# A change to a kernel

A Trainium2 kernel in raw Bass for eight cores. Each change is traced through the code before it is run; then its result is given, and at the end why.

## The inputs

From the reference program:

~~~python
D_MODEL = 1024
BATCH = 16
SEQ = 2048
DEPTH = 1
MEM_LEN = 256
A_HEADS = 8
A_HEAD_DIM = 64
A_WIDTH = A_HEADS * A_HEAD_DIM
MOBA_BLOCK = 256
MOBA_TOPK = 3
Q_BLOCK = 128
G_HEADS = 4
G_WIDTH = D_MODEL - A_WIDTH
G_HEAD_V = G_WIDTH // G_HEADS
G_KEY_WIDTH = G_WIDTH // 2
G_HEAD_K = G_KEY_WIDTH // G_HEADS
G_GATE_RANK = 16
G_GATE_NORM = 16.0
G_CHUNK = 64
MIX_WIDTH = A_WIDTH + G_WIDTH
IN_SPLITS = (A_WIDTH, A_WIDTH, A_WIDTH, G_KEY_WIDTH, G_KEY_WIDTH, G_WIDTH, G_GATE_RANK, G_WIDTH)
IN_COLS = 3 * A_WIDTH + 2 * G_KEY_WIDTH + G_WIDTH + G_GATE_RANK + G_WIDTH
X_HEADS = 4
X_HEAD_DIM = D_MODEL // X_HEADS
D_FF = 4 * D_MODEL
RP_BUCKETS = 32
RP_MAX_DIST = 128
EPS = 1e-6
def setup_inputs(seed: int = 0) -> dict:
    key = jax.random.key(seed)
    ks = jax.random.split(key, 20)
    def nrm(k, shape, scale):
        return jax.random.normal(k, shape, jnp.float32) * scale
    def gain(k, shape):
        return 1.0 + 0.05 * jax.random.normal(k, shape, jnp.float32)
    L = DEPTH
    return {
        "x": nrm(ks[0], (BATCH, SEQ, D_MODEL), 1.0),
        "mem": nrm(ks[1], (BATCH, MEM_LEN, D_MODEL), 1.0),
        "rp_table": nrm(ks[2], (RP_BUCKETS, A_HEADS), 0.5),
        "norm_mix": gain(ks[3], (L, D_MODEL)),
        "w_in": nrm(ks[4], (L, D_MODEL, IN_COLS), D_MODEL ** -0.5),
        "w_gate_up": nrm(ks[5], (L, G_GATE_RANK, G_KEY_WIDTH), G_GATE_RANK ** -0.5),
        "b_gate": nrm(ks[6], (L, G_KEY_WIDTH), 0.1),
        "g_norm": gain(ks[7], (L, G_HEAD_V)),
        "w_out": nrm(ks[8], (L, MIX_WIDTH, D_MODEL), MIX_WIDTH ** -0.5),
        "norm_xattn": gain(ks[9], (L, D_MODEL)),
        "norm_mem": gain(ks[10], (L, D_MODEL)),
        "w_xq": nrm(ks[11], (L, D_MODEL, D_MODEL), D_MODEL ** -0.5),
        "w_xkv": nrm(ks[12], (L, D_MODEL, 2 * D_MODEL), D_MODEL ** -0.5),
        "w_xo": nrm(ks[13], (L, D_MODEL, D_MODEL), D_MODEL ** -0.5),
        "norm_mlp": gain(ks[14], (L, D_MODEL)),
        "w_up": nrm(ks[15], (L, D_MODEL, D_FF), D_MODEL ** -0.5),
        "w_down": nrm(ks[16], (L, D_FF, D_MODEL), D_FF ** -0.5),
        "norm_final": gain(ks[17], (D_MODEL,)),
    }
~~~

## The kernel

This version passes the check below. Parts that the changes do not touch are left out, as marked.

~~~python
import math
from contextlib import ExitStack
from dataclasses import dataclass
import numpy as np
import concourse.bass as bass
import concourse.mybir as mybir
from concourse.bass_utils import run_bass_kernel_spmd
F32 = mybir.dt.float32
BF16 = mybir.dt.bfloat16
AF = mybir.ActivationFunctionType
ALU = mybir.AluOpType
AXL = mybir.AxisListType
D = 1024
MEM = 256
IN_COLS = 3088
DFF = 4096
EPS = 1e-6
NCORES = 8
NT = 16
NG = 4
G = 512
TT = 4
HA, HC = 0, 1
@dataclass
class Job:
# ... lines 26 to 29 left out
    t: int = 0
    c: int = 0
    h: int = 0
    b: int = 0
    free: tuple = ()
    w: int = -1
    keep: bool = False
    src: str = ""
    dst: int = 0
    col: int = 0
    at: int = 0
    xn: int = 0
class Plan:
    def __init__(self):
        self.jobs = []
        self.count = {}
        self.bank_free = {b: () for b in range(8)}
        self.freed_at = {b: b - 8 for b in range(8)}
        self.slabs = []
        self.slab_end = {}
        self.fresh = set()
        self.known = {}
        self.uses = {}
        self.x_loads = 0
        self.x_last = 0
    def n_of(self, kind):
        return self.count.get(kind, 0)
    def add(self, kind, bank=None, frees=None, w=-1, **kw):
        n = self.n_of(kind)
        self.count[kind] = n + 1
        j = Job(kind, n, w=w, **kw)
        if bank is not None:
            j.b = bank
            j.free = self.bank_free[bank]
            assert j.free is not None, (kind, n, bank)
            self.bank_free[bank] = None
            if frees is not None:
                self.release(bank, *[(name, n + 1) for name in frees])
        if w >= 0:
            self.slab_end[w] = (kind + ".pe", n + 1)
            if w in self.fresh:
                self.fresh.discard(w)
                j.keep = True
        self.jobs.append(j)
        return j
    def release(self, bank, *events):
        self.bank_free[bank] = tuple(events)
        self.freed_at[bank] = len(self.jobs)
    def pool(self):
        return min((b for b in range(6) if self.bank_free[b] is not None), key=lambda b: self.freed_at[b])
    def slab(self, name, c0):
        n = len(self.slabs)
        key = (name, c0)
        uses = self.uses.get(key, 0)
        self.uses[key] = uses + 1
        if name == "w_xkv":
            self.slabs.append((key, -1, False))
            return n
        row = self.known.setdefault(key, len(self.known))
        at = row % 2 + (1 if name == "w_in" else 0)
        self.slabs.append((key, row if uses > at else -1, uses == at))
        if uses == at:
            self.fresh.add(n)
        return n
class Filler:
    def __init__(self, att, na, lin, nl, total):
        self.att, self.lin = att, lin
        self.na, self.nl = na, nl
        self.total = total
        self.da = self.dl = 0
        self.sa = self.sl = 0.0
        self.busy = False
    def slot(self, wa, wl):
        self.sa += wa
        self.sl += wl
        if self.total is None:
            return
        while self.dl < self.nl and self.dl < self.nl * self.sl / (0.95 * self.total[1]) - 1e-9:
            self.busy = next(self.lin)
            self.dl += 1
        while self.da < self.na and self.da < self.na * self.sa / (0.98 * self.total[0]) - 1e-9:
            next(self.att)
            self.da += 1
    def settle(self):
        while self.busy:
            self.busy = next(self.lin)
            self.dl += 1
    def end_attention(self):
        for _ in self.att:
            pass
        self.da = self.na
    def end(self):
        self.end_attention()
        for _ in self.lin:
            pass
        self.dl = self.nl
        self.busy = False
        return self.sa, self.sl
def make_plan(nseq):
    first = arrange(nseq, {})
    return arrange(nseq, first.totals)
def arrange(nseq, totals):
    P = Plan()
    P.totals = {}
    ngrp = nseq * NG
    def norm1(src, s, g, t):
        j = P.add("norm1", src=src, s=s, g=g, t=t)
        if src in ("op", "xo"):
            j.at = P.n_of(src)
        elif src != "first":
            P.x_loads += 1
            j.at = 16 * P.x_loads
            j.xn = P.x_last
            P.x_last = j.n + 1
        return j
    def norm2(gain, dst, t):
        P.add("norm2", bank=P.pool(), frees=("norm2.dve",), c=gain, dst=dst, col=t * 128)
    def project_qkv(i, slot):
        s, g = divmod(i, NG)
        a = dict(s=s, g=g)
        hn = P.n_of("norm2")
        w = P.slab("w_in", 0)
        for cb in range(4):
            P.add("qp", bank=P.pool(), frees=("qp.act", "qp.dve"), w=w, c=cb, xn=hn, **a)
            slot(0, 1)
            if cb == 1:
                yield
        w = P.slab("w_in", 512)
        for cb in range(4):
            P.add("kp", bank=P.pool(), frees=("kp.act", "kp.dve"), w=w, c=cb, **a)
            slot(0, 1)
        w = P.slab("w_in", 1024)
        for t in range(4):
            P.add("vp", bank=P.pool(), frees=("vp.act",), w=w, t=t, **a)
            if g >= 2 and t == 1:
                j = P.add("gate", bank=P.pool(), **a)
                P.release(j.b, ("gm.dve", 2 * j.n + 2))
            slot(0, 1)
        yield
        if g >= 2:
            P.add("mt", bank=P.pool(), frees=("mt.act",), **a)
    def project_rest(i, between, slot):
        s, g = divmod(i, NG)
        a = dict(s=s, g=g)
        P.add("lr", bank=P.pool(), frees=("lr.act",), **a)
        w = P.slab("w_in", 1536)
        for cb in range(4):
            P.add("gp", bank=P.pool(), w=w, c=cb, **a)
            P.release(P.jobs[-1].b, ("gp.act" if cb < 2 else "gp.dve", 2 * i + cb % 2 + 1))
            between()
            slot()
        w = P.slab("w_in", 2048)
        for t in range(4):
            P.add("vg", bank=P.pool(), w=w, t=t, **a)
            P.release(P.jobs[-1].b, ("vg.act" if t % 2 == 0 else "vg.dve", 2 * i + t // 2 + 1))
            between()
            slot()
        w = P.slab("w_in", 2576)
        for cb in range(4):
            P.add("rp", bank=P.pool(), frees=("rp.act",), w=w, c=cb, **a)
# ... lines 190 to 195 left out
        def score(idx):
            h, kt = iters[idx]
            i0 = kt - 4 * g
            c = max(0, i0) * 128
            b = P.pool()
            P.add("qk", bank=b, h=h, t=kt, c=c, **a)
            j = P.add("ex", h=h, t=kt, c=c, b=b, col=i0, **a)
            if i0 >= -1:
                P.count["t5"] = P.n_of("t5") + 1
                j.at = P.n_of("t5")
            P.release(b, ("ex.act", j.n + 1))
        def head_out():
            if heads:
                h, last = heads.pop()
                P.add("ho", h=h, b=6 + h % 2, at=last, **a)
                P.release(6 + h % 2, ("ho.dve", P.n_of("ho")))
# ... lines 212 to 227 left out
    def linear(i, norms):
        s, g = divmod(i, NG)
        a = [dict(s=s, g=g, t=t) for t in range(4)]
        def gates(t):
            P.add("ga", bank=P.pool(), frees=("ga.act",), **a[t])
        def sums(t):
            P.add("gb", bank=P.pool(), frees=("gb.act",), **a[t])
# ... lines 235 to 238 left out
        for t in range(4):
# ... lines 240 to 253 left out
            P.add("gr", **a[t])
            P.add("gs", **a[t])
            yield False
            P.add("gn", b=ob, **a[t])
            P.release(ob, ("gn.dve", P.n_of("gn")))
            yield False
            P.add("gf", bank=P.pool(), frees=("gf.dve",), **a[t])
            if norms:
                norm1("x", (i + 1) // NG, (i + 1) % NG, t)
                yield True
                yield True
                norm2(0, HA, t)
            yield False
    def filler(i):
        norms = 0 < i < ngrp - 1
        if i >= ngrp:
            return Filler(iter(()), 0, iter(()), 0, totals.get(i))
        return Filler(attention(i), 8 * (4 * (i % NG) + 4) + 2, linear(i, norms), 2 + 4 * (9 if norms else 7), totals.get(i))
    def memory_kv(s, slot, between):
        hn = P.n_of("norm2")
        for c in range(4):
            w = P.slab("w_xkv", c * 512)
            if c < 2:
                for cb in range(4):
# ... lines 278 to 280 left out
                    slot(0.5, 0.5)
                    between(c * 4 + cb)
            else:
                for mt in range(2):
                    n = P.n_of("vx")
                    P.add("vx", bank=P.pool(), w=w, s=s, t=mt, c=c - 2)
                    P.release(P.jobs[-1].b, ("vx.act" if mt % 2 == 0 else "vx.dve", n // 2 + 1))
                    slot(1, 1)
    def cross(ci, slot, late):
        b = dict(s=ci // NG, g=ci % NG)
        w = P.slab("w_xq", 0)
        def xq(h):
            hn = P.n_of("norm2")
            for c2 in range(2):
                P.add("xq", bank=P.pool(), frees=("xq.act",), w=w, h=h, c=c2, xn=hn if h == 0 else 0, **b)
                slot(1, 1)
        if late:
            early = [P.add("xa", bank=P.pool(), w=w, c=c2, xn=P.n_of("norm2"), **b) for c2 in range(2)]
            norm2(1, HC, 3)
            for j in early:
                P.add("xq", w=w, c=j.c, b=j.b, xn=P.n_of("norm2"), col=384, **b)
                P.release(j.b, ("xq.act", P.n_of("xq")))
        else:
            xq(0)
        slot(0.5, 0)
        for h in range(4):
            for mt in range(2):
                P.add("xs", bank=P.pool(), frees=("xs.act",), h=h, c=mt, **b)
            if h + 1 < 4:
                if h + 1 == 2:
                    w = P.slab("w_xq", 512)
                xq(h + 1)
            else:
                slot(2, 1)
            P.add("xl", bank=P.pool(), frees=("xln.act",), h=h, **b)
            for c2 in range(2):
                P.add("xv", bank=P.pool(), frees=("xv.dve",), h=h, c=c2, **b)
            slot(1, 1)
    def residual(kind, ws, ci, gain):
        b = dict(s=ci // NG, g=ci % NG)
        for t in range(TT):
            for c in range(2):
                P.add(kind, bank=P.pool(), frees=(kind + ".dve",), w=ws[c], t=t, c=c, **b)
                if t == 3:
                    norm2(gain, HC, 1 + c)
                if c:
                    if t == 2:
                        norm2(gain, HC, 0)
                    norm1(kind, b["s"], b["g"], t)
                yield t
    def up(ci, q, slot):
        b = dict(s=ci // NG, g=ci % NG, h=q)
        hn = P.n_of("norm2")
        for c in range(2):
            w = P.slab("w_up", q * 1024 + c * 512)
            early = []
            if q == 0 and c == 0:
                for cb in range(3):
                    early.append(P.add("ua", bank=P.pool(), w=w, c=cb, xn=hn, **b))
                    slot(0, 0)
                norm2(2, HC, 3)
            for cb in range(4):
                if cb < len(early):
                    P.add("up", w=w, c=c * 4 + cb, b=early[cb].b, xn=hn + 1, col=384, **b)
                    P.release(early[cb].b, ("up.act", P.n_of("up")))
                    slot(1, 1)
                else:
                    P.add("up", bank=P.pool(), frees=("up.act",), w=w, c=c * 4 + cb, xn=P.n_of("norm2") if q == 0 and c == 0 else 0, **b)
                    slot(1, 1)
    def down(ci, q, slot):
        b = dict(s=ci // NG, g=ci % NG, h=q)
        for c in range(2):
            w = P.slab("w_down", (q, c))
            for t in range(TT):
                P.add("dn", bank=P.pool(), frees=("dn.dve",), w=w, c=c, t=t, **b)
                slot(1, 1)
                if q == 3 and c == 1 and t:
                    P.add("fin", s=b["s"], g=b["g"], t=t - 1)
    def last_fin(ci):
        P.add("fin", s=ci // NG, g=ci % NG, t=TT - 1)
        if ci + 1 < ngrp - 1:
            P.add("xload", s=(ci + 1) // NG, g=(ci + 1) % NG)
    def nothing(*_):
        pass
# ... lines 365 to 374 left out
    for i in range(ngrp + 1):
        ci = i - 1
# ... lines 377 to 385 left out
                P.totals[0] = f.end()
            for _ in steps:
                pass
        else:
            last_fin(i - 2)
        f = filler(i)
        waits = []
        if ci >= 0:
            ws = (P.slab("w_out", 0), P.slab("w_out", 512))
            for _ in residual("op", ws, ci, 1):
                pass
            waits = [3]
        else:
            for mt in range(2):
                norm2(3, HC, mt)
        def between():
            if waits:
                norm2(1, HC, waits.pop(0))
        if i < ngrp:
            project_rest(i, between, (lambda: f.slot(1, 0)) if ci < 0 else (lambda: f.slot(0.5, 0)))
        if i == ngrp - 1:
            for t in range(3):
                P.add("xpre", t=t, at=P.x_last)
        if ci < 0:
            def next_norm(k):
                if k % 2 == 1:
                    norm2(0, HA, k // 2)
                else:
                    norm1("x", 0, 1, k // 2)
            memory_kv(0, f.slot, next_norm)
            f.end_attention()
            continue
        cross(ci, f.slot, bool(waits))
        f.settle()
        ws = (P.slab("w_xo", 0), P.slab("w_xo", 512))
        for t in residual("xo", ws, ci, 2):
            f.slot(2 if t < 2 else 0, 0)
        kv = i < ngrp and i % NG == 0
        for q in range(4):
            if kv and q == 3:
                f.settle()
                for mt in range(2):
                    norm1("mem", i // NG, 0, mt)
                up(ci, q, lambda wa, wl: f.slot(wa, 0))
                for mt in range(2):
                    norm2(3, HC, mt)
            else:
                up(ci, q, f.slot)
# ... lines 434 to 436 left out
        P.totals[i] = f.end()
# ... lines 438 to 441 left out
def build(nseq=2, T=2048):
    P = make_plan(nseq)
    nc = bass.Bass("TRN2", target_bir_lowering=False)
    def dt(name, shape, dtype=F32, kind="ExternalInput"):
        return nc.dram_tensor(name, shape, dtype, kind=kind).ap()
# ... lines 447 to 465 left out
    def slab_view(name, c0):
        if name == "w_down":
            q, c = c0
            return w_down_d.rearrange("(q k p) n -> p q k n", k=8, p=128)[:, q, :, c * 512:(c + 1) * 512]
        return dram_w[name].rearrange("(k p) c -> p k c", p=128)[:, :, c0:c0 + 512]
    with ExitStack() as st:
        def sb(name, shape, dtype):
            return st.enter_context(nc.sbuf_tensor("sb_" + name, shape, dtype))
        S = {}
        for name in (
                "norm2.pe qp.pe kp.pe vp.pe gp.pe vg.pe lr.pe rp.pe gate.pe mt.pe qk.pe pv.pe ga.pe gb.pe gk.pe gc.pe gd.pe "
                "ge.pe gf.pe kx.pe vx.pe op.pe xq.pe xs.pe xl.pe xv.pe xo.pe up.pe dn.pe "
                "ssq.act lnv.act rstd.act qp.act kp.act vp.act gp.act vg.act lr.act ga.act sp.act rp.act mt.act "
                "ex.act hln.act ho.act gb.act gk.act gd.act gln.act gr.act gs.act kx.act vx.act xq.act xs.act xln.act xl.act "
                "up.act fsq.act fln.act fr.act "
                "const.dve t5c.dve start.dve xn.dve norm2.dve qp.dve kp.dve ks.dve gp.dve vg.dve gm.dve top.dve "
                "gate.dve t5.dve ho.dve gq.dve gc.dve gr.dve gn.dve ge.dve gf.dve kx.dve vx.dve op.dve xv.dve xo.dve up.dve "
                "dn.dve fin.dve "
                "cst blk aug wgl mask t5in gfin xt w0 w1 w2 k0 k1 k2 out0 out1 out2 out3 x1_0 x1_1 x1_2 x1_3").split():
            S[name] = st.enter_context(nc.semaphore(name.replace(".", "_")))
        cst = sb("cst", [128, 448], F32)
        ident_f = cst[:, 0:128]
        triU = cst[:, 128:256]
        causal = cst[:, 256:384]
        pbias = cst[:, 384:448]
        ident_b = sb("ident_b", [128, 128], BF16)
        ones_b = sb("ones_b", [128, 128], BF16)
        KTx = sb("KTx", [128, 8, T], BF16)
        VA = sb("VA", [128, NT, 4, 192], BF16)
# ... lines 495 to 497 left out
        gains = [vecs[:, 8 * i:8 * i + 8] for i in range(4)]
# ... lines 499 to 505 left out
        stat = sb("stat", [128, 48], F32)
        fstat = sb("fstat", [128, 12], F32)
        xt = sb("xt", [128, D], F32)
        xn = sb("xn", [128, 2, D], BF16)
        hAC = sb("hAC", [128, 2, 8, G], BF16)
# ... lines 511 to 515 left out
        QKG = sb("QKG", [128, 4, G], BF16)
        QGT, KGT = QKG[:, 0:2, :], QKG[:, 2:4, :]
# ... lines 518 to 521 left out
        PT = sb("PT", [128, 3, G], BF16)
# ... lines 523 to 543 left out
        vx = sb("vx", [128, 2, D], BF16)
# ... lines 545 to 548 left out
        pb = [st.enter_context(nc.psum_tensor("pbank%d" % i, [128, 512], F32)) for i in range(8)]
        pbh = [pb[i][:, :].bitcast(BF16) for i in range(8)]
        def pe_program(e):
            e.wait_ge(S["cst"], 32)
            e.wait_ge(S["const.dve"], 1)
            for j in P.jobs:
                for name, value in j.free:
                    e.wait_ge(S[name], value)
                bank = pb[j.b]
                wk = wsl[:, j.w % 3]
                gi = j.s * NG + j.g
                tsl = slice(j.t * 128, (j.t + 1) * 128)
                if j.w >= 0:
                    e.wait_ge(S["w%d" % (j.w % 3)], 16 * (j.w // 3 + 1))
                if j.kind == "norm2":
                    e.wait_ge(S["xn.dve"], j.n + 1)
                    for k in range(8):
                        i = e.transpose(pbh[j.b][:, k * 128:(k + 1) * 128], xn[:, j.n % 2, k * 128:(k + 1) * 128], ident_b[:])
                    i.then_inc(S["norm2.pe"], 1)
                elif j.kind in ("qp", "kp", "gp", "rp"):
                    if j.kind == "qp":
                        e.wait_ge(S["norm2.dve"], j.xn)
                    for k in range(8):
                        i = e.matmul(bank[:, :], wk[:, k, j.c * 128:(j.c + 1) * 128], hAC[:, HA, k, :], start=k == 0, stop=k == 7)
                    i.then_inc(S[j.kind + ".pe"], 1)
                elif j.kind in ("vp", "vg"):
                    for k in range(8):
                        i = e.matmul(bank[:, :], hAC[:, HA, k, tsl], wk[:, k, :], start=k == 0, stop=k == 7)
                    i.then_inc(S[j.kind + ".pe"], 1)
                elif j.kind == "lr":
                    if j.n == 0:
                        e.wait_ge(S["wgl"], 16)
                    for k in range(8):
                        i = e.matmul(bank[0:16, :], wglr[:, k, :], hAC[:, HA, k, :], start=k == 0, stop=k == 7)
                    i.then_inc(S["lr.pe"], 1)
                elif j.kind == "gate":
                    e.wait_ge(S["qp.act"], 4 * (gi + 1))
                    e.wait_ge(S["qp.dve"], 4 * (gi + 1))
                    e.wait_ge(S["ks.dve"], j.n + 1)
                    for t in range(4):
# ... lines 589 to 597 left out
                elif j.kind == "qk":
                    if j.h == 0 and j.t == 0:
                        e.wait_ge(S["qp.act"], 4 * (gi + 1))
                        e.wait_ge(S["qp.dve"], 4 * (gi + 1))
                        e.wait_ge(S["kp.act"], 4 * (gi + 1))
                        e.wait_ge(S["kp.dve"], 4 * (gi + 1))
# ... lines 604 to 609 left out
                    e.matmul(bank[:, j.c:512], KTx[0:73, j.h, tsl], QTx[0:73, j.h, j.c:512],
                             start=True, stop=True).then_inc(S["qk.pe"], 1)
                elif j.kind == "pv":
                    if j.h == 0 and j.t == 0:
# ... lines 614 to 619 left out
                elif j.kind == "ga":
# ... lines 621 to 623 left out
                    if j.n == 0:
                        e.wait_ge(S["aug"], 32)
                    e.matmul(bank[:, 0:256], glrT[0:17, tsl], w_aug[0:17, :], start=True, stop=True).then_inc(S["ga.pe"], 1)
                elif j.kind == "gb":
                    e.wait_ge(S["sp.act"], j.n + 1)
# ... lines 629 to 665 left out
                elif j.kind == "kx":
                    if j.c == 0:
                        e.wait_ge(S["norm2.dve"], j.xn)
                    for k in range(8):
                        i = e.matmul(bank[:, 0:256], wk[:, k, (j.c % 4) * 128:(j.c % 4 + 1) * 128], hAC[:, HC, k, 0:256],
                                     start=k == 0, stop=k == 7)
                    i.then_inc(S["kx.pe"], 1)
                elif j.kind == "vx":
                    for k in range(8):
                        i = e.matmul(bank[:, :], hAC[:, HC, k, tsl], wk[:, k, :], start=k == 0, stop=k == 7)
                    i.then_inc(S["vx.pe"], 1)
                elif j.kind == "op":
                    for k in range(8):
                        if j.t == 0 and j.c == 0:
                            if k < 4:
                                e.wait_ge(S["ho.dve"], gi * 8 + 2 * k + 2)
                            elif k == 4:
                                e.wait_ge(S["gf.dve"], (gi + 1) * 4)
                        i = e.matmul(bank[:, :], mixT[:, k, tsl], wk[:, k, :], start=k == 0, stop=k == 7)
                    i.then_inc(S["op.pe"], 1)
                elif j.kind in ("xa", "xq"):
                    if j.xn:
                        e.wait_ge(S["norm2.dve"], j.xn)
                    cb = (j.h % 2) * 2 + j.c
                    c0, c1 = (0, 384) if j.kind == "xa" else (j.col, 512)
                    for k in range(8):
                        i = e.matmul(bank[:, c0:c1], wk[:, k, cb * 128:(cb + 1) * 128], hAC[:, HC, k, c0:c1],
                                     start=k == 0, stop=k == 7)
                    if j.kind == "xq":
                        i.then_inc(S["xq.pe"], 1)
                elif j.kind == "xs":
                    e.wait_ge(S["xq.act"], 2 * (j.n // 2 + 1))
                    if j.h == 0 and j.g == 0:
                        e.wait_ge(S["kx.act"], 4 * (j.s + 1))
# ... lines 700 to 709 left out
                elif j.kind == "xv":
                    if j.h == 0 and j.g == 0:
                        e.wait_ge(S["vx.act"], 2 * (j.s + 1))
                        e.wait_ge(S["vx.dve"], 2 * (j.s + 1))
                    c0 = (2 * j.h + j.c) * 128
                    for mt in range(2):
                        i = e.matmul(bank[:, :], vx[:, mt, c0:c0 + 128], PTx[:, mt, :], start=mt == 0, stop=mt == 1)
                    i.then_inc(S["xv.pe"], 1)
                elif j.kind == "xo":
                    for k in range(8):
                        if j.t == 0 and j.c == 0:
                            e.wait_ge(S["xv.dve"], 8 * gi + k + 1)
                        i = e.matmul(bank[:, :], big[:, k, tsl], wk[:, k, :], start=k == 0, stop=k == 7)
                    i.then_inc(S["xo.pe"], 1)
                elif j.kind in ("ua", "up"):
                    if j.xn:
                        e.wait_ge(S["norm2.dve"], j.xn)
                    cb = j.c % 4
                    c0, c1 = (0, 384) if j.kind == "ua" else (j.col, 512)
# ... lines 729 to 731 left out
                    if j.kind == "up":
                        i.then_inc(S["up.pe"], 1)
                elif j.kind == "dn":
                    for k in range(8):
                        if j.t == 0 and j.c == 0:
                            e.wait_ge(S["up.dve"], j.n // 8 * 8 + k + 1)
                        i = e.matmul(bank[:, :], big[:, k, tsl], wk[:, k, :], start=k == 0, stop=k == 7)
                    i.then_inc(S["dn.pe"], 1)
        def act_program(e):
            for j in P.jobs:
                bank = pb[j.b]
                gi = j.s * NG + j.g
                if j.kind == "norm1":
                    sl = 3 * (j.n % 16)
                    ssq, lnv, rs = stat[:, sl:sl + 1], stat[:, sl + 1:sl + 2], stat[:, sl + 2:sl + 3]
                    if j.src in ("op", "xo"):
                        e.wait_ge(S[j.src + ".dve"], j.at)
                        src = x1[:, j.t, :]
                    elif j.src == "first":
                        e.wait_ge(S["x1_%d" % j.t], 16)
                        src = x1[:, j.t, :]
                    else:
                        e.wait_ge(S["xt"], j.at)
                        src = xt[:, :]
                    if j.n >= 2:
                        e.wait_ge(S["norm2.pe"], j.n - 1)
                    e.activation(xn[:, j.n % 2, :], src, AF.Square, accum_out=ssq).then_inc(S["ssq.act"], 1)
                    e.wait_ge(S["ssq.act"], j.n + 1)
                    e.activation(lnv, ssq, AF.Ln, bias=EPS, scale=1.0 / D).then_inc(S["lnv.act"], 1)
                    e.wait_ge(S["lnv.act"], j.n + 1)
                    e.activation(rs, lnv, AF.Exp, scale=-0.5).then_inc(S["rstd.act"], 1)
                elif j.kind == "qp":
                    if j.n == 0:
                        e.wait_ge(S["start.dve"], 1)
                    e.wait_ge(S["qp.pe"], j.n + 1)
                    e.activation(QTx[0:64, 2 * j.c, :], bank[0:64, :], AF.Copy, scale=0.125).then_inc(S["qp.act"], 1)
                elif j.kind == "kp":
                    e.wait_ge(S["kp.pe"], j.n + 1)
# ... lines 770 to 787 left out
                elif j.kind == "rp":
                    e.wait_ge(S["rp.pe"], j.n + 1)
                    e.activation(mixT[:, 4 + j.c, :], bank[:, :], AF.Silu).then_inc(S["rp.act"], 1)
                elif j.kind == "mt":
                    e.wait_ge(S["mt.pe"], j.n + 1)
                    if j.n:
                        e.wait_ge(S["mask"], 128 * j.n)
                    e.copy(mk[:, :], pbh[j.b][0:64, 0:512]).then_inc(S["mt.act"], 1)
                elif j.kind == "ex":
                    if j.at:
                        e.wait_ge(S["t5.dve"], j.at)
                    else:
                        e.wait_ge(S["qk.pe"], j.n + 1)
                    e.activation(PT[:, j.n % 3, j.c:512], bank[:, j.c:512], AF.Exp).then_inc(S["ex.act"], 1)
                elif j.kind == "ho":
                    lo, oo = (64, 0) if j.h % 2 == 0 else (0, 64)
                    e.wait_ge(S["pv.pe"], j.at)
                    if j.n:
                        e.wait_ge(S["ho.dve"], j.n)
# ... lines 807 to 821 left out
                elif j.kind == "gk":
                    e.wait_ge(S["gk.pe"], j.n + 1)
                    e.copy(khat[:, :], pbh[j.b][:, 0:256]).then_inc(S["gk.act"], 1)
                elif j.kind == "gd":
                    e.wait_ge(S["gd.pe"], j.n + 1)
                    e.activation(o_r[:, :, :].rearrange("p a b -> p (a b)"), bank[:, :], AF.Square).then_inc(S["gd.act"], 1)
                elif j.kind == "gr":
                    gs = gstat[:, j.n % 2, :]
# ... lines 830 to 839 left out
                elif j.kind == "vx" and j.t == 0:
                    e.wait_ge(S["vx.pe"], j.n + 1)
                    e.copy(vx[:, j.t, j.c * 512:(j.c + 1) * 512], bank[:, :]).then_inc(S["vx.act"], 1)
                elif j.kind == "xq":
                    e.wait_ge(S["xq.pe"], j.n + 1)
                    e.activation(qxT[:, j.c, :], bank[:, :], AF.Copy, scale=1.0 / 16).then_inc(S["xq.act"], 1)
                elif j.kind == "xs":
                    e.wait_ge(S["xs.pe"], j.n + 1)
# ... lines 848 to 855 left out
                elif j.kind == "up":
                    e.wait_ge(S["up.pe"], j.n + 1)
                    if j.n >= 2:
                        e.wait_ge(S["up.dve"], j.n - 1)
                    e.activation(rtmp[:, j.n % 2, :], bank[:, :], AF.Relu).then_inc(S["up.act"], 1)
                elif j.kind == "fin":
                    sl = 3 * j.t
                    ssq, lnv, rs = fstat[:, sl:sl + 1], fstat[:, sl + 1:sl + 2], fstat[:, sl + 2:sl + 3]
                    e.wait_ge(S["dn.dve"], 32 * gi + 29 + j.t)
                    e.activation(rtmp[:, :, :].rearrange("p a b -> p (a b)"), x1[:, j.t, :], AF.Square,
                                 accum_out=ssq).then_inc(S["fsq.act"], 1)
                    e.wait_ge(S["fsq.act"], j.n + 1)
                    e.activation(lnv, ssq, AF.Ln, bias=EPS, scale=1.0 / D).then_inc(S["fln.act"], 1)
                    e.wait_ge(S["fln.act"], j.n + 1)
                    e.activation(rs, lnv, AF.Exp, scale=-0.5).then_inc(S["fr.act"], 1)
        def dve_program(e):
            e.memset(ones_b[:], 1.0)
            e.wait_ge(S["cst"], 32)
            e.tensor_copy(ident_b[:], ident_f).then_inc(S["const.dve"], 1)
            for j in P.jobs:
                bank = pb[j.b]
# ... lines 877 to 890 left out
                        e.memset(QTx[64:72, :, :], 1.0)
                    e.memset(S_f[:, :, :], 0.0)
                    e.memset(S_b[:, :, :], 0.0)
                    e.memset(ksum_f[:, :, :], 0.0).then_inc(S["start.dve"], 1)
                    e.wait_ge(S["start.dve"], j.s + 1)
                elif j.kind == "norm1":
                    src = xt[:, :] if j.src in ("x", "mem") else x1[:, j.t, :]
                    sl = 3 * (j.n % 16)
                    e.wait_ge(S["rstd.act"], j.n + 1)
                    e.tensor_scalar(xn[:, j.n % 2, :], src, stat[:, sl + 2:sl + 3], None, ALU.mult).then_inc(S["xn.dve"], 1)
                elif j.kind == "norm2":
                    e.wait_ge(S["norm2.pe"], j.n + 1)
                    e.tensor_tensor(hAC[:, j.dst, :, j.col:j.col + 128], pbh[j.b].rearrange("p (a b) -> p a b", b=128),
                                    gains[j.c].unsqueeze(2).to_broadcast([128, 8, 128]), ALU.mult).then_inc(S["norm2.dve"], 1)
                elif j.kind == "qp":
                    e.wait_ge(S["qp.pe"], j.n + 1)
                    e.tensor_scalar(QTx[0:64, 2 * j.c + 1, :], bank[64:128, :], 0.125, None, ALU.mult).then_inc(S["qp.dve"], 1)
                elif j.kind == "kp":
                    e.wait_ge(S["kp.pe"], j.n + 1)
                    e.tensor_copy(KTx[0:64, 2 * j.c + 1, j.g * G:(j.g + 1) * G], bank[64:128, :])
                    e.wait_ge(S["kp.act"], j.n + 1)
                    e.tensor_reduce(ksum_f[:, j.c, 2 * j.g:2 * j.g + 2], bank[:, :].rearrange("p (a b) -> p a b", b=256),
                                    AXL.X, ALU.add).then_inc(S["kp.dve"], 1)
                    if j.c == 3 and j.g >= 2:
                        e.wait_ge(S["kp.dve"], j.n + 1)
                        e.tensor_scalar(ksum_x[:, :, 0, :], ksum_f[0:64, :, :], 1.0 / 256, None, ALU.mult)
                        e.tensor_scalar(ksum_x[:, :, 1, :], ksum_f[64:128, :, :], 1.0 / 256, None,
                                        ALU.mult).then_inc(S["ks.dve"], 1)
                elif j.kind == "gp" and j.c >= 2:
                    e.wait_ge(S["gp.pe"], j.n + 1)
# ... lines 921 to 924 left out
                elif j.kind == "gate":
                    e.wait_ge(S["gate.pe"], j.n + 1)
                    for half in range(2):
                        B = 2 * j.g + half
# ... lines 929 to 958 left out
                elif j.kind == "ho":
                    oo = 0 if j.h % 2 == 0 else 64
                    e.wait_ge(S["ho.act"], j.n + 1)
                    e.tensor_tensor(mixT[oo:oo + 64, j.h // 2, :], bank[oo:oo + 64, :], rl[oo:oo + 64, :],
                                    ALU.mult).then_inc(S["ho.dve"], 1)
                elif j.kind == "gq":
                    e.wait_ge(S["gb.act"], j.n + 1)
# ... lines 966 to 976 left out
                elif j.kind == "gc":
                    e.wait_ge(S["gc.pe"], j.n + 1)
                    e.tensor_tensor(ATm[:, :, :], bank[:, :].rearrange("p (a b) -> p a b", b=128),
                                    causal.unsqueeze(1).to_broadcast([128, 4, 128]), ALU.mult).then_inc(S["gc.dve"], 1)
                elif j.kind == "gr":
                    e.wait_ge(S["gd.act"], j.n + 1)
                    e.tensor_reduce(gstat[:, j.n % 2, 0:4], o_r[:, :, :], AXL.X, ALU.add).then_inc(S["gr.dve"], 1)
                elif j.kind == "gn":
                    e.wait_ge(S["gr.act"], j.n + 1)
                    e.tensor_tensor(o_r[:, :, :], bank[:, :].rearrange("p (a b) -> p a b", b=128),
                                    gstat[:, j.n % 2, 8:12].unsqueeze(2).to_broadcast([128, 4, 128]),
                                    ALU.mult).then_inc(S["gn.dve"], 1)
                elif j.kind == "ge":
                    e.wait_ge(S["ge.pe"], j.n + 1)
# ... lines 991 to 997 left out
                elif j.kind == "gf":
                    e.wait_ge(S["gf.pe"], j.n + 1)
                    if j.t == 0:
                        e.wait_ge(S["rp.act"], 4 * (gi + 1))
                    mx = mixT[:, 4:8, tsl]
                    e.scalar_tensor_tensor(mx, bank[:, :].rearrange("p (a b) -> p a b", b=128), gnorm, mx, ALU.mult,
                                           ALU.mult).then_inc(S["gf.dve"], 1)
                elif j.kind == "kx" and j.n % 2:
                    e.wait_ge(S["kx.pe"], j.n + 1)
                    e.tensor_copy(kxT[:, j.c, :], bank[:, 0:256]).then_inc(S["kx.dve"], 1)
                elif j.kind == "vx" and j.t == 1:
                    e.wait_ge(S["vx.pe"], j.n + 1)
                    e.tensor_copy(vx[:, j.t, j.c * 512:(j.c + 1) * 512], bank[:, :]).then_inc(S["vx.dve"], 1)
                elif j.kind in ("op", "xo", "dn"):
                    if j.kind == "op" and j.c == 0:
# ... lines 1013 to 1015 left out
                    if j.kind == "dn" and j.h == 0 and j.t == 0 and j.c == 0:
                        e.wait_ge(S["xo.dve"], 8 * (gi + 1))
                    if j.kind == "dn" and j.h:
                        e.wait_ge(S["dn.dve"], j.n - 7)
                    e.wait_ge(S[j.kind + ".pe"], j.n + 1)
                    xs = x1[:, j.t, j.c * 512:(j.c + 1) * 512]
# ... lines 1022 to 1026 left out
                elif j.kind == "xv":
                    e.wait_ge(S["xl.act"], j.n // 2 + 1)
                    e.wait_ge(S["xv.pe"], j.n + 1)
                    e.tensor_tensor(big[:, 2 * j.h + j.c, :], bank[:, :], rlx[:, :], ALU.mult).then_inc(S["xv.dve"], 1)
                elif j.kind == "up":
                    e.wait_ge(S["up.act"], j.n + 1)
                    r = rtmp[:, j.n % 2, :]
                    e.tensor_tensor(big[:, j.c, :], r, r, ALU.mult).then_inc(S["up.dve"], 1)
                elif j.kind == "fin":
                    sl = 3 * j.t
# ... lines 1037 to 1039 left out
                    e.scalar_tensor_tensor(x1[:, j.t, :], x1[:, j.t, :], fstat[:, sl + 2:sl + 3], gfin[:, :], ALU.mult,
                                           ALU.mult).then_inc(S["fin.dve"], 1)
        def sp_program(e):
            e.dma_start(out=cst[:], in_=cst_d).then_inc(S["cst"], 16)
            e.dma_start(out=vecs[:], in_=vecs_d).then_inc(S["cst"], 16)
            for j in P.jobs:
                gi = j.s * NG + j.g
                if j.kind == "norm1" and j.src in ("x", "mem"):
                    if j.xn:
                        e.wait_ge(S["xn.dve"], j.xn)
                    t0 = j.t * 128 + (j.g * G if j.src == "x" else 0)
                    src = (x_d if j.src == "x" else mem_d)[j.s, t0:t0 + 128, :]
                    e.dma_start(out=xt[:, :], in_=src).then_inc(S["xt"], 16)
                elif j.kind == "xload":
                    for t in range(TT):
# ... lines 1055 to 1062 left out
                elif j.kind == "xpre":
                    if j.t < 2:
                        e.wait_ge(S["rp.pe"], 4 * NG * nseq)
                    elif j.t == 2:
                        e.wait_ge(S["xn.dve"], j.at)
                    else:
                        e.wait_ge(S["gq.dve"], 4 * NG * nseq)
                    t0 = T - G + j.t * 128
                    e.dma_start(out=x_last[j.t], in_=x_d[nseq - 1, t0:t0 + 128, :]).then_inc(S["x1_%d" % j.t], 16)
                elif j.kind == "fin":
                    e.wait_ge(S["fin.dve"], j.n + 1)
                    t0 = j.g * G + j.t * 128
                    e.dma_start(out=out_d[j.s, t0:t0 + 128, :], in_=x1[:, j.t, :]).then_inc(S["out%d" % j.t], 16)
                elif j.kind == "mt":
                    e.wait_ge(S["mt.act"], j.n + 1)
                    for h in range(8):
                        e.dma_start(out=QTx[64:72, h, :], in_=mk[h * 8:(h + 1) * 8, :]).then_inc(S["mask"], 16)
                elif j.keep:
                    key = P.slabs[j.w][0]
                    e.wait_ge(S["w%d" % (j.w % 3)], 16 * (j.w // 3 + 1))
                    e.dma_start(out=wcopy_d[P.known[key]], in_=wsl[:, j.w % 3]).then_inc(S["k%d" % (j.w % 3)], 16)
            for t in range(TT):
                e.wait_ge(S["out%d" % t], 16 * NG * nseq)
        def pool_program(e):
            kept = [0, 0, 0]
            for i, ((name, c0), row, first) in enumerate(P.slabs):
# ... lines 1089 to 1094 left out
                if i >= 3:
                    end, value = P.slab_end[i - 3]
                    e.wait_ge(S[end], value)
                    if P.slabs[i - 3][2]:
                        kept[i % 3] += 16
# ... lines 1100 to 1107 left out
                def _(e):
                    pe_program(e)
                @block.scalar
                def _(e):
                    act_program(e)
                @block.vector
                def _(e):
                    dve_program(e)
                @block.gpsimd
                def _(e):
                    pool_program(e)
                @block.sync
                def _(e):
                    sp_program(e)
    return nc
def _rel_bucket_np(d):
    d = np.maximum(d, 0)
    large = 16 + (np.log(np.maximum(d, 1).astype(np.float32) / np.float32(16)) / np.float32(math.log(128 / 16))
                  * np.float32(16)).astype(np.int32)
    large = np.minimum(large, 31)
    return np.where(d < 16, d, large)
# ... lines 1129 to 1154 left out
    rp = np.asarray(rp_table, np.float32)
# ... lines 1156 to 1165 left out
_NC_CACHE = {}
# ... lines 1167 to 1170 left out
    Bt, T, _ = x.shape
# ... lines 1172 to 1194 left out
~~~

## The check

Each version is built for the chip and then run in the instruction-level simulator with its race detector on. The run must end, and the outputs must be finite and agree with the reference within bounds. A version can fail by a data race, a semaphore race, a deadlock, NaN or inf, wrong values, a read of memory that it has not written, or a refusal by the build. The simulator fills memory that was never written with NaN and refuses most reads of bytes that still belong to an earlier tile. The race detector takes semaphore waits and drains, with what follows from them, as order. Queue order serves between TensorE's matmuls and transposes, except in the row-tile case below; on another engine it does not order a compute instruction's write after an earlier compute instruction's read, whatever the distance. It also counts as data races, when nothing orders them, two engines on one PSUM bank and 32-partition quadrant, reads included; two matmuls from different row tiles of one tiling mode into one bank and quadrant; and two Pool instructions in which different Q7 cores both read or both write the same 16 partitions, the cores being counted from each operand's start partition. A wait on an engine's compute instruction covers its earlier compute instructions. Most reads of SBUF or PSUM bytes last written under another tensor's name are refused, padding included.

## Change 1, to the kernel above

~~~diff
--- before.py
+++ after.py
@@ -39,6 +39,9 @@
     col: int = 0
     at: int = 0
     xn: int = 0
+    xg: int = 0
+    slot: int = 0
+    hold: tuple = ()
 class Plan:
     def __init__(self):
         self.jobs = []
@@ -52,6 +55,10 @@
         self.uses = {}
         self.x_loads = 0
         self.x_last = 0
+        self.xn_used = [(), ()]
+        self.norms = 0
+        self.nd = [0, 0]
+        self.nd_open = []
     def n_of(self, kind):
         return self.count.get(kind, 0)
     def add(self, kind, bank=None, frees=None, w=-1, **kw):
@@ -133,7 +140,8 @@
     P.totals = {}
     ngrp = nseq * NG
     def norm1(src, s, g, t):
-        j = P.add("norm1", src=src, s=s, g=g, t=t)
+        n = P.n_of("norm1")
+        j = P.add("norm1", src=src, s=s, g=g, t=t, slot=n % 2, hold=P.xn_used[n % 2])
         if src in ("op", "xo"):
             j.at = P.n_of(src)
         elif src != "first":
@@ -143,14 +151,25 @@
             P.x_last = j.n + 1
         return j
     def norm2(gain, dst, t):
-        P.add("norm2", bank=P.pool(), frees=("norm2.dve",), c=gain, dst=dst, col=t * 128)
+        P.norms += 1
+        j = P.add("norm2", bank=P.pool(), frees=("norm2.dve",), c=gain, dst=dst, col=t * 128, slot=(P.norms - 1) % 2, at=P.norms)
+        P.xn_used[j.slot] = (("norm2.pe", j.n + 1),)
+    def normd(dst, t, *readers):
+        P.norms += 1
+        j = P.add("normd", dst=dst, col=t * 128, slot=(P.norms - 1) % 2, at=P.norms, hold=readers)
+        P.nd[j.slot] += 16
+        P.xn_used[j.slot] = (("nd%d" % j.slot, P.nd[j.slot]),)
+        P.nd_open.append((j.slot, P.nd[j.slot]))
+    def normg(gain, dst, t):
+        slot, value = P.nd_open.pop(0)
+        P.add("normg", c=gain, dst=dst, col=t * 128, slot=slot, at=value)
     def project_qkv(i, slot):
         s, g = divmod(i, NG)
         a = dict(s=s, g=g)
         hn = P.n_of("norm2")
         w = P.slab("w_in", 0)
         for cb in range(4):
-            P.add("qp", bank=P.pool(), frees=("qp.act", "qp.dve"), w=w, c=cb, xn=hn, **a)
+            P.add("qp", bank=P.pool(), frees=("qp.act", "qp.dve"), w=w, c=cb, xn=hn, xg=P.n_of("normg"), **a)
             slot(0, 1)
             if cb == 1:
                 yield
@@ -260,9 +279,10 @@
             P.add("gf", bank=P.pool(), frees=("gf.dve",), **a[t])
             if norms:
                 norm1("x", (i + 1) // NG, (i + 1) % NG, t)
+                normd(HA, t, ("rp.pe", 4 * (i + 1)))
                 yield True
                 yield True
-                norm2(0, HA, t)
+                normg(0, HA, t)
             yield False
     def filler(i):
         norms = 0 < i < ngrp - 1
@@ -290,9 +310,9 @@
         b = dict(s=ci // NG, g=ci % NG)
         w = P.slab("w_xq", 0)
         def xq(h):
-            hn = P.n_of("norm2")
+            hg = P.n_of("normg")
             for c2 in range(2):
-                P.add("xq", bank=P.pool(), frees=("xq.act",), w=w, h=h, c=c2, xn=hn if h == 0 else 0, **b)
+                P.add("xq", bank=P.pool(), frees=("xq.act",), w=w, h=h, c=c2, xg=hg if h == 0 else 0, **b)
                 slot(1, 1)
         if late:
             early = [P.add("xa", bank=P.pool(), w=w, c=c2, xn=P.n_of("norm2"), **b) for c2 in range(2)]
@@ -316,17 +336,19 @@
             for c2 in range(2):
                 P.add("xv", bank=P.pool(), frees=("xv.dve",), h=h, c=c2, **b)
             slot(1, 1)
-    def residual(kind, ws, ci, gain):
+    def residual(kind, ws, ci, gain, by_dma):
         b = dict(s=ci // NG, g=ci % NG)
         for t in range(TT):
             for c in range(2):
                 P.add(kind, bank=P.pool(), frees=(kind + ".dve",), w=ws[c], t=t, c=c, **b)
-                if t == 3:
+                if t == 3 and not by_dma:
                     norm2(gain, HC, 1 + c)
                 if c:
-                    if t == 2:
+                    if t == 2 and not by_dma:
                         norm2(gain, HC, 0)
                     norm1(kind, b["s"], b["g"], t)
+                    if by_dma:
+                        normd(HC, t, ("up.pe", P.n_of("up")), ("vx.pe", P.n_of("vx")))
                 yield t
     def up(ci, q, slot):
         b = dict(s=ci // NG, g=ci % NG, h=q)
@@ -392,15 +414,16 @@
         waits = []
         if ci >= 0:
             ws = (P.slab("w_out", 0), P.slab("w_out", 512))
-            for _ in residual("op", ws, ci, 1):
+            for _ in residual("op", ws, ci, 1, i < ngrp):
                 pass
-            waits = [3]
+            waits = [3] if i == ngrp else [None, 0, 1, None, 2, None, 3]
         else:
             for mt in range(2):
                 norm2(3, HC, mt)
         def between():
-            if waits:
-                norm2(1, HC, waits.pop(0))
+            t = waits.pop(0) if waits else None
+            if t is not None:
+                normg(1, HC, t)
         if i < ngrp:
             project_rest(i, between, (lambda: f.slot(1, 0)) if ci < 0 else (lambda: f.slot(0.5, 0)))
         if i == ngrp - 1:
@@ -418,7 +441,7 @@
         cross(ci, f.slot, bool(waits))
         f.settle()
         ws = (P.slab("w_xo", 0), P.slab("w_xo", 512))
-        for t in residual("xo", ws, ci, 2):
+        for t in residual("xo", ws, ci, 2, False):
             f.slot(2 if t < 2 else 0, 0)
         kv = i < ngrp and i % NG == 0
         for q in range(4):
@@ -480,7 +503,7 @@
                 "up.act fsq.act fln.act fr.act "
                 "const.dve t5c.dve start.dve xn.dve norm2.dve qp.dve kp.dve ks.dve gp.dve vg.dve gm.dve top.dve "
                 "gate.dve t5.dve ho.dve gq.dve gc.dve gr.dve gn.dve ge.dve gf.dve kx.dve vx.dve op.dve xv.dve xo.dve up.dve "
-                "dn.dve fin.dve "
+                "dn.dve fin.dve normg.dve nd0 nd1 "
                 "cst blk aug wgl mask t5in gfin xt w0 w1 w2 k0 k1 k2 out0 out1 out2 out3 x1_0 x1_1 x1_2 x1_3").split():
             S[name] = st.enter_context(nc.semaphore(name.replace(".", "_")))
         cst = sb("cst", [128, 448], F32)
@@ -561,13 +584,15 @@
                 if j.w >= 0:
                     e.wait_ge(S["w%d" % (j.w % 3)], 16 * (j.w // 3 + 1))
                 if j.kind == "norm2":
-                    e.wait_ge(S["xn.dve"], j.n + 1)
+                    e.wait_ge(S["xn.dve"], j.at)
                     for k in range(8):
-                        i = e.transpose(pbh[j.b][:, k * 128:(k + 1) * 128], xn[:, j.n % 2, k * 128:(k + 1) * 128], ident_b[:])
+                        i = e.transpose(pbh[j.b][:, k * 128:(k + 1) * 128], xn[:, j.slot, k * 128:(k + 1) * 128], ident_b[:])
                     i.then_inc(S["norm2.pe"], 1)
                 elif j.kind in ("qp", "kp", "gp", "rp"):
                     if j.kind == "qp":
                         e.wait_ge(S["norm2.dve"], j.xn)
+                        if j.xg:
+                            e.wait_ge(S["normg.dve"], j.xg)
                     for k in range(8):
                         i = e.matmul(bank[:, :], wk[:, k, j.c * 128:(j.c + 1) * 128], hAC[:, HA, k, :], start=k == 0, stop=k == 7)
                     i.then_inc(S[j.kind + ".pe"], 1)
@@ -686,6 +711,8 @@
                 elif j.kind in ("xa", "xq"):
                     if j.xn:
                         e.wait_ge(S["norm2.dve"], j.xn)
+                    if j.xg:
+                        e.wait_ge(S["normg.dve"], j.xg)
                     cb = (j.h % 2) * 2 + j.c
                     c0, c1 = (0, 384) if j.kind == "xa" else (j.col, 512)
                     for k in range(8):
@@ -753,9 +780,9 @@
                     else:
                         e.wait_ge(S["xt"], j.at)
                         src = xt[:, :]
-                    if j.n >= 2:
-                        e.wait_ge(S["norm2.pe"], j.n - 1)
-                    e.activation(xn[:, j.n % 2, :], src, AF.Square, accum_out=ssq).then_inc(S["ssq.act"], 1)
+                    for name, value in j.hold:
+                        e.wait_ge(S[name], value)
+                    e.activation(xn[:, j.slot, :], src, AF.Square, accum_out=ssq).then_inc(S["ssq.act"], 1)
                     e.wait_ge(S["ssq.act"], j.n + 1)
                     e.activation(lnv, ssq, AF.Ln, bias=EPS, scale=1.0 / D).then_inc(S["lnv.act"], 1)
                     e.wait_ge(S["lnv.act"], j.n + 1)
@@ -897,11 +924,15 @@
                     src = xt[:, :] if j.src in ("x", "mem") else x1[:, j.t, :]
                     sl = 3 * (j.n % 16)
                     e.wait_ge(S["rstd.act"], j.n + 1)
-                    e.tensor_scalar(xn[:, j.n % 2, :], src, stat[:, sl + 2:sl + 3], None, ALU.mult).then_inc(S["xn.dve"], 1)
+                    e.tensor_scalar(xn[:, j.slot, :], src, stat[:, sl + 2:sl + 3], None, ALU.mult).then_inc(S["xn.dve"], 1)
                 elif j.kind == "norm2":
                     e.wait_ge(S["norm2.pe"], j.n + 1)
                     e.tensor_tensor(hAC[:, j.dst, :, j.col:j.col + 128], pbh[j.b].rearrange("p (a b) -> p a b", b=128),
                                     gains[j.c].unsqueeze(2).to_broadcast([128, 8, 128]), ALU.mult).then_inc(S["norm2.dve"], 1)
+                elif j.kind == "normg":
+                    e.wait_ge(S["nd%d" % j.slot], j.at)
+                    ht = hAC[:, j.dst, :, j.col:j.col + 128]
+                    e.tensor_tensor(ht, ht, gains[j.c].unsqueeze(2).to_broadcast([128, 8, 128]), ALU.mult).then_inc(S["normg.dve"], 1)
                 elif j.kind == "qp":
                     e.wait_ge(S["qp.pe"], j.n + 1)
                     e.tensor_scalar(QTx[0:64, 2 * j.c + 1, :], bank[64:128, :], 0.125, None, ALU.mult).then_inc(S["qp.dve"], 1)
@@ -1073,6 +1104,11 @@
                     e.wait_ge(S["fin.dve"], j.n + 1)
                     t0 = j.g * G + j.t * 128
                     e.dma_start(out=out_d[j.s, t0:t0 + 128, :], in_=x1[:, j.t, :]).then_inc(S["out%d" % j.t], 16)
+                elif j.kind == "normd":
+                    e.wait_ge(S["xn.dve"], j.at)
+                    for name, value in j.hold:
+                        e.wait_ge(S[name], value)
+                    e.dma_start(out=hAC[:, j.dst, :, j.col:j.col + 128], in_=xn[:, j.slot, :], transpose=True).then_inc(S["nd%d" % j.slot], 16)
                 elif j.kind == "mt":
                     e.wait_ge(S["mt.act"], j.n + 1)
                     for h in range(8):
~~~

### Trace

1. Hunks in order.
- `Job` gains `xg`, `slot`, `hold`; `Plan` gains `xn_used`, `norms`, `nd`, `nd_open`.
- `norm1` carries a `slot` and a `hold` list. `norm2` gets `slot` and `at` from `P.norms`.
- New `normd` (DMA transpose of `xn` into `hAC`) and `normg` (gain multiply in place in `hAC`).
- `qp` gains a `normg.dve` wait; `linear` uses `normd`/`normg` for HA.
- `xq` trades its `norm2` wait for `xg`; `residual("op", ...)` uses `normd` for HC when `i < ngrp`; `waits` becomes a seven-entry list.
- Semaphores `normg.dve`, `nd0`, `nd1` are added.
- PE, ACT and DVE index `xn` by `j.slot`; ACT waits on `j.hold`; DVE gets `normg`; SP gets `normd`.

2. Do slot and `at` still pair each transpose with its own `norm1`? `norm1` number n uses slot n%2, and the k-th transpose of either kind uses (k-1)%2 with `at=k`. This needs FIFO pairing. In `residual("op")` by DMA, each `norm1` is followed at once by `normd`. In the `xo` residual the order is norm1(0), norm1(1), norm2(0), norm1(2), norm2(1), norm2(2), norm1(3), then `norm2(2, HC, 3)` in `up`. Could a linear `norm1` slip in before that last one? `f.settle()` precedes the residual, its slots pass wl=0, and the early `ua` calls use `slot(0, 0)`, so `dl` cannot move. The memory pair at q==3 also follows a settle and uses `f.slot(wa, 0)`. Pairing holds.

3. Is `xn` safe to overwrite? `norm1` takes `xn_used[n % 2]` at planning time, so the transpose two places back must already be planned. For op by DMA at t=2, slot a was set by normd(0) to `("nd a", v)`. For `xo` at t=2, norm2(0) is added just before norm1(2). At the last step of `xo`, norm2(1) and norm2(2) precede norm1(3). The first two have empty holds, matching the old `j.n >= 2`. DVE's write of `xn` follows through `rstd.act`. The DMA waits `xn.dve >= j.at` before reading. Closed in both directions.

4. Can an `nd` wait be met by the wrong increments? In the first op group, normd(0) takes slot a to 16, normd(1) slot b, and normd(2) slot a to 32. normd(2) waits for xn.dve of norm1(2), whose ACT part waited nd a >= 16. The Trainium skill's DMA page warns that two DMAs in flight on one semaphore can fake a completion; this hold keeps one in flight per slot. `normg` pops `nd_open` in FIFO order: op pushes four, pops at 0, 1, 2, 3. Linear pushes one and pops it two yields later.

Are the op entries drained before linear pushes? `project_rest` calls `between()` eight times (4 gp, 4 vg) against seven entries, and its slots give wl=0, so linear stays still. The list is empty by `cross`, hence `late` is False. At i==ngrp, `waits=[3]` and `by_dma` is False, so the old late path runs whole.

5. HC writes by DMA: who still reads HC? The PE readers are xa/xq, kx, vx, ua/up. The hold is `("up.pe", P.n_of("up"))` and `("vx.pe", ...)`. At i=1, up is 0 and vx is 4, covering memory_kv(0), since kx precedes vx on PE. At a middle group, all 32 ups per earlier group are counted and xq lies before up on PE. A wait on a PE instruction covers its earlier ones. Earlier DVE writes of HC are reached through the `norm2.dve`/`normg.dve` waits those PE readers made. The `norm2` wait lost from `xq` covers only columns now written by `normg`; `hg` at h==0 counts all four. Later `norm2` writes to HC wait `norm2.pe`, behind xq on PE. Closed.

6. HA writes in `linear(i)`: hold `("rp.pe", 4 * (i + 1))`. Groups 0..i give four rp each, and qp, kp, vp, lr, gp, vg all precede rp on PE. `normd` is planned after `project_rest(i)`, so this waits on an earlier job. The next `qp` waits both `norm2.dve` and `normg.dve` at the plan's current counts. Group 1 still comes by `norm2` in `next_norm`, group ngrp-1 by linear at i=ngrp-2. `xpre` for t<2 waits all rp; the definition of `x_last` is left out, but if it lies over HA, every normg precedes qp and so rp.

7. Does SP in-order issue form a cycle? Every wait of `normd` (xn.dve, up.pe, vx.pe, rp.pe) refers to jobs earlier in `P.jobs`. DVE's `normg` waits for an earlier SP job; ACT's hold likewise. A `keep` copy behind a `normd` is delayed, which delays Pool's slab i+3, but the normd depends only on jobs before that keep. The printed parts always point backwards; parts of `sp_program` and `pool_program` are left out. The PE pool loses some `norm2` users, so `P.pool()` has no less room.

8. Were other orders carried by the removed transposes? x1: DVE's later xo add follows its own `rstd.act` wait, so ACT's Square read is done. xt: the reload waits `xn.dve`. stat columns, reused every 16 norms: ACT's hold on nd chains back through xn.dve to DVE's read. rtmp, mixT and big are guarded by pe semaphores of their own kinds. Nothing printed leans on the lost transposes.

9. Is the DMA legal? `out=hAC[:, dst, :, col:col+128]` is [128, 8, 128] BF16, `in_=xn[:, slot, :]` is [128, 1024] BF16. By the skill's DMA page it must be HWDGE, 2-byte, into SBUF, with partitions a multiple of 16 and 32-byte alignment: SP issues it, dtype is BF16, partitions are 128, col steps are 256 bytes. Would two in flight corrupt each other? That concerns different streams, and all printed transposes come from SP. Element mapping: the consumer needs out[p, k, t] = in[t, 128k + p], the natural reading of 128-column blocks. The Trainium skill does not say how the builder treats a 3-D destination, so this stays a residual risk.

10. `normg`: both inputs and the output are in SBUF on all 128 partitions, start quadrant 0, with identical in-place access. The gain operand is the same broadcast as in `norm2`. `vecs` arrives under `cst >= 32`, which DVE waits at its start. The PSUM transpose was BF16 too, so rounding matches. Three semaphores more stay below the 256 on the core, of which some are reserved.

11. Weighing: no ordering fault and no slot mismatch was found. The riskiest new access is the DMA write into HC during op, closed by the `up.pe`/`vx.pe` hold and `normg`'s `nd` wait. What remains is the builder's acceptance and layout of the transposing DMA with a [128, 8, 128] destination. The forecast is a pass.

Verdict before the run: it passes the check (chance of passing: 75 in 100).

### Result

The version passed the check. It also gave the right result on a Trainium2 chip.

## Why change 1 passed

A near version failed with a semaphore race:

~~~text
SemaphoreRace: Activation (I-15577) waits for semaphore $191 nd >= 16, which can be met by SP (I-24494) (incremented it to 16) and also by SP (I-24498) (incremented it to 32): on hardware the wait may pass after either.
~~~

From that version to this one:

~~~diff
--- before.py
+++ after.py
@@ -58,4 +58,6 @@
         self.xn_used = [(), ()]
         self.norms = 0
+        self.nd = [0, 0]
+        self.nd_open = []
     def n_of(self, kind):
         return self.count.get(kind, 0)
@@ -156,7 +158,10 @@
         P.norms += 1
         j = P.add("normd", dst=dst, col=t * 128, slot=(P.norms - 1) % 2, at=P.norms, hold=readers)
-        P.xn_used[j.slot] = (("nd", 16 * (j.n + 1)),)
+        P.nd[j.slot] += 16
+        P.xn_used[j.slot] = (("nd%d" % j.slot, P.nd[j.slot]),)
+        P.nd_open.append((j.slot, P.nd[j.slot]))
     def normg(gain, dst, t):
-        P.add("normg", c=gain, dst=dst, col=t * 128)
+        slot, value = P.nd_open.pop(0)
+        P.add("normg", c=gain, dst=dst, col=t * 128, slot=slot, at=value)
     def project_qkv(i, slot):
         s, g = divmod(i, NG)
@@ -499,5 +504,5 @@
                 "const.dve t5c.dve start.dve xn.dve norm2.dve qp.dve kp.dve ks.dve gp.dve vg.dve gm.dve top.dve "
                 "gate.dve t5.dve ho.dve gq.dve gc.dve gr.dve gn.dve ge.dve gf.dve kx.dve vx.dve op.dve xv.dve xo.dve up.dve "
-                "dn.dve fin.dve normg.dve nd "
+                "dn.dve fin.dve normg.dve nd0 nd1 "
                 "cst blk aug wgl mask t5in gfin xt w0 w1 w2 k0 k1 k2 out0 out1 out2 out3 x1_0 x1_1 x1_2 x1_3").split():
             S[name] = st.enter_context(nc.semaphore(name.replace(".", "_")))
@@ -926,5 +931,5 @@
                                     gains[j.c].unsqueeze(2).to_broadcast([128, 8, 128]), ALU.mult).then_inc(S["norm2.dve"], 1)
                 elif j.kind == "normg":
-                    e.wait_ge(S["nd"], 16 * (j.n + 1))
+                    e.wait_ge(S["nd%d" % j.slot], j.at)
                     ht = hAC[:, j.dst, :, j.col:j.col + 128]
                     e.tensor_tensor(ht, ht, gains[j.c].unsqueeze(2).to_broadcast([128, 8, 128]), ALU.mult).then_inc(S["normg.dve"], 1)
@@ -1104,5 +1109,5 @@
                     for name, value in j.hold:
                         e.wait_ge(S[name], value)
-                    e.dma_start(out=hAC[:, j.dst, :, j.col:j.col + 128], in_=xn[:, j.slot, :], transpose=True).then_inc(S["nd"], 16)
+                    e.dma_start(out=hAC[:, j.dst, :, j.col:j.col + 128], in_=xn[:, j.slot, :], transpose=True).then_inc(S["nd%d" % j.slot], 16)
                 elif j.kind == "mt":
                     e.wait_ge(S["mt.act"], j.n + 1)
~~~

`normd` hands the transpose to a DMA, so two transposes are in flight together: SP issues the second once `xn.dve` counts its own `norm1`, without waiting for the first to land.

In the near version both raised one `nd` by 16. The message says that Activation's wait for `nd >= 16` can be met by the SP increment to 16 and also by the one to 32. Only `normd` raises `nd`, so those are the first two `normd`, both of the first op residual, and the wait is the `hold` of that residual's third `norm1`, about to overwrite the first's `xn` half. The DMA page of the Trainium skill states the rule: two DMAs in flight on one semaphore can mix their partial counts, so each in-flight slot needs its own.

Here the DMA raises `S["nd%d" % j.slot]`, and `P.xn_used[j.slot] = (("nd%d" % j.slot, P.nd[j.slot]),)` makes the next `norm1` of that slot wait for the full count. That `norm1`'s `xn.dve` increment in turn gates the next `normd` of the slot. Each semaphore therefore has one transpose in flight: the first takes its slot to 16, and the third goes out only after that. `normg` takes its slot and count from the FIFO `nd_open`, so it waits for its own transpose.

The trace in hindsight. Step 4 decided it: "this hold keeps one in flight per slot" is the property that the near version lacked, and its counts of 16 and 32 on slot a recount correctly. One remark of step 8 is false: `rtmp` is guarded not by a pe semaphore but by `up.dve`, for which ACT waits before it rewrites a half, and at `fin` by `dn.dve`; the order it argues for holds all the same. The result settles the doubt of step 9: the build took the transposing DMA with a [128, 8, 128] destination, and the right result on the chip confirms its block layout. Step 6's `xpre` remark was conditional on the left-out definition of `x_last`, and its claim about the next `qp` also needs the left-out planning lines to place all four `normg` of a group before that `qp`. Step 7 left parts of `sp_program` and `pool_program` open; the run ended without deadlock.

To carry over. When a transpose moves from an engine to DMAs over two alternating buffers, and both can be in flight while one is waited for alone, check that each buffer has its own completion semaphore and that the next DMA on it is issued only after a wait for the previous full count.
